# A change to a kernel

A Trainium2 kernel in Tile. Each change is traced through the code before it is run; then its result is given, and at the end why.

## The inputs

From the reference program:

~~~python
D_MODEL = 1024
BATCH = 1
SEQ = 1024
DEPTH = 2
N_META = 16
D_RNN = D_MODEL
LRU_HEADS = 16
LRU_HEAD_DIM = D_RNN // LRU_HEADS
CONV_A = 4
LRU_C = 8.0
D_CONV = D_MODEL
CONV_B = 3
N_GROUPS = 4
EXPERTS_PER_GROUP = 8
N_EXPERTS = N_GROUPS * EXPERTS_PER_GROUP
TOP_K = 2
D_EXPERT = D_MODEL // 2
BLK = 128
N_MIXERS = 2
N_A_LAYERS = (DEPTH + 1) // 2
N_B_LAYERS = DEPTH // 2
ALPHA = (2.0 * DEPTH) ** 0.25
BETA = (8.0 * DEPTH) ** -0.25
LN_EPS = 1e-5
kernel_name = "hybrid_rglru_shortconv_hmoe_deepnorm"
_drawn_inputs = setup_inputs
def setup_inputs(seed: int = 0) -> dict:
    key = jax.random.key(seed)
    ks = jax.random.split(key, 24)
    def nrm(k, shape, scale):
        return jax.random.normal(k, shape, jnp.float32) * scale
    u = jax.random.uniform(ks[10], (N_A_LAYERS, D_RNN), jnp.float32, 0.9, 0.999)
    a0 = u ** (1.0 / LRU_C)
    lru_lambda = jnp.log(a0) - jnp.log1p(-a0)
    return {
        "x": nrm(ks[0], (BATCH, SEQ, D_MODEL), 1.0),
        "meta_tokens": nrm(ks[1], (N_META, D_MODEL), 1.0),
        "lru_w_in": nrm(ks[2], (N_A_LAYERS, D_MODEL, 2 * D_RNN), D_MODEL ** -0.5),
        "lru_conv_w": nrm(ks[3], (N_A_LAYERS, CONV_A, D_RNN), CONV_A ** -0.5),
        "lru_conv_b": nrm(ks[4], (N_A_LAYERS, D_RNN), 0.01),
        "lru_w_a": nrm(ks[5], (N_A_LAYERS, LRU_HEADS, LRU_HEAD_DIM, LRU_HEAD_DIM), LRU_HEAD_DIM ** -0.5),
        "lru_b_a": nrm(ks[6], (N_A_LAYERS, D_RNN), 0.01),
        "lru_w_i": nrm(ks[7], (N_A_LAYERS, LRU_HEADS, LRU_HEAD_DIM, LRU_HEAD_DIM), LRU_HEAD_DIM ** -0.5),
        "lru_b_i": nrm(ks[8], (N_A_LAYERS, D_RNN), 0.01),
        "lru_lambda": lru_lambda,
        "lru_w_out": nrm(ks[9], (N_A_LAYERS, D_RNN, D_MODEL), BETA * D_RNN ** -0.5),
        "sc_w_in": nrm(ks[11], (N_B_LAYERS, D_MODEL, 3 * D_CONV), D_MODEL ** -0.5),
        "sc_conv_w": nrm(ks[12], (N_B_LAYERS, CONV_B, D_CONV), CONV_B ** -0.5),
        "sc_w_out": nrm(ks[13], (N_B_LAYERS, D_CONV, D_MODEL), BETA * D_CONV ** -0.5),
        "moe_w_group": nrm(ks[14], (DEPTH, D_MODEL, N_GROUPS), D_MODEL ** -0.5),
        "moe_b_group": nrm(ks[15], (DEPTH, N_GROUPS), 0.01),
        "moe_w_expert": nrm(ks[16], (DEPTH, D_MODEL, N_EXPERTS), D_MODEL ** -0.5),
        "moe_b_expert": nrm(ks[17], (DEPTH, N_GROUPS, EXPERTS_PER_GROUP), 0.01),
        "moe_w_gate": nrm(ks[18], (DEPTH, N_EXPERTS, D_MODEL, D_EXPERT), D_MODEL ** -0.5),
        "moe_w_up": nrm(ks[19], (DEPTH, N_EXPERTS, D_MODEL, D_EXPERT), D_MODEL ** -0.5),
        "moe_w_down": nrm(ks[20], (DEPTH, N_EXPERTS, D_EXPERT, D_MODEL), BETA * D_EXPERT ** -0.5),
        "ln_g": 1.0 + nrm(ks[21], (DEPTH, 2, D_MODEL), 0.02),
        "ln_b": nrm(ks[22], (DEPTH, 2, D_MODEL), 0.02),
    }
def setup_inputs(seed=0):
    import zlib
    import numpy as np
    out = dict(_drawn_inputs(seed))
    spreads = {}
    factors = {'meta_tokens': 2.791,
     'lru_conv_b': 3.072,
     'lru_b_a': 49.766,
     'lru_b_i': 52.925,
     'moe_b_group': 29.095,
     'moe_b_expert': 8.0}
    for name, (base, spread) in spreads.items():
        noise = np.random.default_rng([zlib.crc32(name.encode()), seed]).standard_normal(out[name].shape)
        drawn = base * np.exp(spread * noise) if base else spread * noise
        out[name] = __import__('jax').numpy.asarray(drawn.astype(out[name].dtype))
    for name, factor in factors.items():
        out[name] = (out[name] * factor).astype(out[name].dtype)
    return out
~~~

## The kernel

This version passes the check below. Parts that the changes do not touch are left out, as marked.

~~~python
import math
from contextlib import ExitStack
import concourse.bass as bass
import concourse.tile as tile
from concourse import mybir
from concourse.bass import ds
from concourse.masks import make_identity
from concourse._compat import with_exitstack
F32 = mybir.dt.float32
F32R = mybir.dt.float32r
BF = mybir.dt.bfloat16
I32 = mybir.dt.int32
AF = mybir.ActivationFunctionType
OP = mybir.AluOpType
AX = mybir.AxisListType
D = 1024
S = 1024
NM = 16
T = S + NM
KD = D // 128
NG = 4
NE = 32
F = 512
KF = F // 128
SLOT = 128
# ... lines 26 to 40 stand in the diff
@with_exitstack
def hybrid(ctx, tc, x, meta_tokens, lru_w_in, lru_conv_w, lru_conv_b, lru_w_a, lru_b_a, lru_w_i, lru_b_i,
           lru_lambda, lru_w_out, sc_w_in, sc_conv_w, sc_w_out, moe_w_group, moe_b_group, moe_w_expert,
           moe_b_expert, moe_w_gate, moe_w_up, moe_w_down, ln_g, ln_b, out, dbg=None, cap=SLOT, stop=None):
    nc = tc.nc
    dbg = dbg or {}
    NLV = -(-(S + 2) // SLOT) if cap == SLOT else -(-(S + 2 - cap) // SLOT) + 1
    NCOL = NLV * NE
    NOV = (2 * (S + 2)) // SLOT if cap == SLOT else 64
    cst = ctx.enter_context(tc.tile_pool(name="cst", bufs=1))
    pgs = ctx.enter_context(tc.tile_pool(name="pgs", bufs=1))
    sml = ctx.enter_context(tc.tile_pool(name="sml", bufs=2))
    psp = ctx.enter_context(tc.tile_pool(name="psp", bufs=1, space=bass.MemoryType.PSUM))
    drm = ctx.enter_context(tc.tile_pool(name="drm", bufs=1, space=bass.MemoryType.DRAM))
    ctx.enter_context(tc.manual_schedule())
    V, A, P, PE, SP = nc.vector, nc.scalar, nc.gpsimd, nc.tensor, nc.sync
# ... lines 57 to 59 left out
    def page(dt=F32, name="pg"):
        live[0] += 1
        assert live[0] <= NPAGES, f"{live[0]} pages at {name}"
        return pgs.tile([128, PAGE], dt, name=name, tag="pg", bufs=NPAGES)
    def free(*ts):
        live[0] -= len(ts)
    def bank(name="bk"):
        return psp.tile([128, 512], F32, name=name, tag="bk", bufs=8)
    def f(ap):
        return ap.bitcast(F32)
    def split(src, hi, lo, eng=V):
        A.activation(hi, src, AF.Copy)
        eng.tensor_tensor(lo, src, f(hi), op=OP.subtract)
# ... lines 73 to 77 left out
        items.append(dict(src=src, shape=shape))
# ... lines 79 to 100 left out
    so_it = [item(wrow(sc_w_out[0], 128 * c, 1), (1, D)) for c in range(KD)]
# ... lines 102 to 121 left out
    limit = [wo_it[-1] + 1]
    def pump(maxlive):
        while live[0] < maxlive and n_loaded[0] < limit[0]:
            load_next()
    def need(i, ahead=1, eng=V):
# ... lines 127 to 131 left out
    ident = cst.tile([128, 128], F32, name="ident")
# ... lines 133 to 146 left out
    yout = cst.tile([128, D], F32, name="yout")
# ... lines 148 to 150 left out
    for r0, src in ((0, lru_conv_w[0].rearrange("t (c p) -> (t c) p", p=128)),
# ... lines 152 to 158 left out
        P.dma_start(par_r[r0:r0 + src.shape[0]], src)
    for w, src in enumerate((ln_g, ln_b)):
        for l in range(2):
            r0 = 16 * w + 8 * l
            P.dma_start(par_r2[r0:r0 + 8], src[l, 0].rearrange("(c p) -> c p", p=128))
    par = cst.tile([128, 136], F32, name="par")
    hb2 = cst.tile([128, 2, KD], F32, name="hb2")
    ecst = cst.tile([128, KD], F32, name="ecst")
    V.memset(ecst, math.e)
# ... lines 168 to 174 stand in the diff
    iota32, iota32b, onef, vmask, pcol, lcol, thr = (cst.tile([128, n], F32, name=nm) for nm, n in
                                   (("iota32", NE), ("iota32b", NE), ("onef", NE), ("vmask", 1), ("pcol", 1), ("lcol", 1),
                                    ("thr", 16)))
    tri, ones, rank1 = (cst.tile([128, 128], BF, name=nm) for nm in ("tri", "ones", "rank1"))
    idcol = cst.tile([128, 11], BF, name="idcol")
    wsum = [cst.tile([128, NG + NE], F32, name=f"ws{l}") for l in range(2)]
    def load_gates():
        for t, w in zip(xg, (lru_w_a, lru_w_i)):
            P.memset(t[:, :D], 0.0)
            tv = t[:, :D].rearrange("p (c n) -> p c n", c=KD)
# ... lines 185 to 190 left out
    def small_constants():
        load_router(0)
        P.iota(iota32, pattern=[[1, NE]], base=0, channel_multiplier=0, allow_small_or_imprecise_dtypes=True)
        jp = yout[:, :128]
        P.iota(jp, pattern=[[1, 128]], base=0, channel_multiplier=-1, allow_small_or_imprecise_dtypes=True)
        V.memset(ones, 1.0)
        P.iota(rank1, pattern=[[1, 128]], base=1, channel_multiplier=0, allow_small_or_imprecise_dtypes=True)
# ... lines 198 to 200 left out
        P.iota(thr, pattern=[[SLOT, 16]], base=cap, channel_multiplier=0, allow_small_or_imprecise_dtypes=True)
        for l in range(2):
            rows = S + (2 if l == 0 else 0)
# ... lines 204 to 206 left out
            for w, st in ((0, 0), (1, rows)):
                if l == 0:
                    P.iota(ri[:, 0:1, :, w], pattern=[[0, 1], [st, 2]], base=S, channel_multiplier=1)
                o = 1 - l
                P.iota(ri[:, o:o + 8, :, w], pattern=[[128, 8], [st, 2]], base=0, channel_multiplier=1)
            recs.append(r)
            b = cst.tile([128, NG + NE], F32, name=f"rb{l}")
            bg, be = moe_b_group[l], moe_b_expert[l]
            P.dma_start(b[:, :NG], bass.AP(tensor=bg.tensor, offset=bg.offset, ap=[[0, 128], [1, NG]]))
            P.dma_start(b[:, NG:], bass.AP(tensor=be.tensor, offset=be.offset, ap=[[0, 128], [1, NE]]))
# ... lines 217 to 223 stand in the diff
        for l in range(2):
            for c0 in range(0, 4 * NCOL, 512):
                n = min(512, 4 * NCOL - c0)
                P.dma_start(tabs[l].rearrange("(s c) w -> s (c w)", s=SLOT)[:, c0:c0 + n], dumm[:, :n])
        free(dumm)
        for t in xg:
            P.memset(t, 0.0)
    def late_constants():
        jp = yout[:, :128]
        V.tensor_scalar(iota32b, iota32, 64.0, None, op0=OP.add)
# ... lines 234 to 239 left out
    def load_ln(l, n):
        for t, (key, w) in zip(xg, (("g", ln_g), ("b", ln_b))):
# ... lines 242 to 255 stand in the diff
    def ln_shift(d, n=128):
        nb = sml.tile([128, 1], F32, name="nb", bufs=6)
        V.scalar_tensor_tensor(nb[:n], d["mv"][:n, 0:1], -1.0, d["rs"][:n], op0=OP.mult, op1=OP.mult)
        d["nb"] = nb
    def ln_normal(s, d, n=128):
        ln_shift(d, n)
        A.activation(s[:n, :D], s[:n, :D], AF.Identity, bias=d["nb"][:n], scale=d["rs"][:n])
# ... lines 263 to 269 left out
    def transposes(src):
        bks = []
        for a in range(2):
            bk = bank("tr")
            for i in range(4):
                k = 4 * a + i
                PE.transpose(bk[:, 128 * i:128 * i + 128], src[:, 128 * k:128 * k + 128], ident)
            bks.append(bk)
# ... lines 278 to 283 stand in the diff
        v = hT[:, :D].rearrange("p (k n) -> p k n", k=KD)
        n = NG + NE
        for k in range(KD):
# ... lines 287 to 293 stand in the diff
            V.scalar_tensor_tensor(L[:, i], st["lg"][:, n * i:n * i + n], nrm[j]["rs"], L[:, i],
                                   op0=OP.mult, op1=OP.add)
        g4 = L[:, :, :NG]
        def bc(ap, w):
# ... lines 298 to 309 stand in the diff
            V.reciprocal(rg, rg)
            yield
            V.scalar_tensor_tensor(tg, tg, 1.0, rg, op0=OP.add, op1=OP.mult)
            yield
            V.tensor_reduce(sg, tg, axis=AX.X, op=OP.add)
            yield
            V.reciprocal(sg, sg)
            yield
        gates = gate_steps()
        V.tensor_reduce(gm, g4, axis=AX.X, op=OP.max)
        V.tensor_tensor(tg, g4, bc(gm, NG), op=OP.subtract)
        A.activation(tg, tg, AF.Tanh, scale=0.5)
        V.tensor_tensor(c4, g4, bc(gm, NG), op=OP.is_equal)
        V.scalar_tensor_tensor(c4, c4, -64.0, row(iota32b, NG), op0=OP.mult, op1=OP.add)
        V.tensor_reduce(gi, c4, axis=AX.X, op=OP.min)
        V.tensor_tensor(c4, row(iota32, NG), bc(gi, NG), op=OP.not_equal)
        V.scalar_tensor_tensor(em.rearrange("p m (g e) -> p m g e", g=NG), c4[:, :, :, None].to_broadcast(e4), -1e30,
                               L[:, :, NG:].rearrange("p m (g e) -> p m g e", g=NG), op0=OP.mult, op1=OP.add)
        for i in range(2):
# ... lines 329 to 333 left out
            else:
                V.tensor_tensor(dv[:, 0], vals[:, 0], vals[:, 1], op=OP.subtract)
                A.activation(dv[:, 1], dv[:, 0], AF.Tanh, scale=-0.5)
                A.activation(dv[:, 0], dv[:, 0], AF.Tanh, scale=0.5)
            V.scalar_tensor_tensor(tmp, tmp, -64.0, row(iota32b, NE), op0=OP.mult, op1=OP.add)
            next(gates, None)
            V.tensor_reduce(ix[:, i], tmp, axis=AX.X, op=OP.min)
            next(gates, None)
# ... lines 342 to 356 stand in the diff
    scat = []
    slot0 = [cst.tile([128, 1], F32, name=f"slot0{l}") for l in range(2)]
    row0 = cst.tile([128, 1], I32, name="row0")
    def route_send(l, m, pos, tiles, st, early, mid, late):
        oh, ix, M = st["oh"], st["ix"], st["M"]
        rk = bank("rk")
        prev = macc.get(l)
        for i in range(m):
            o = rk[:, NE * i:NE * i + NE]
            PE.matmul(o, tri, M[:, i], start=True, stop=prev is None and i == 0)
            for q in range(i):
# ... lines 368 to 374 stand in the diff
        acc = sm([NE], "macc", BF, bufs=2)
        parts = [M[:, i] for i in range(m)] + ([prev] if prev is not None else [])
        V.tensor_tensor(acc, parts[0], parts[1], op=OP.add)
        for p in parts[2:]:
            V.tensor_tensor(acc, acc, p, op=OP.add)
# ... lines 380 to 399 stand in the diff
            for i in range(2):
                P.memset(spacer, 0.0)
                dm = P.indirect_dma_start(out=tabs[l], out_offset=bass.IndirectOffsetOnAxis(ap=di[:n, i, t:t + 1], axis=0),
                                          in_=recs[l][:n, pos + t, i, :], in_offset=None)
                for o in scat:
                    tc.declare_no_dep(dm.ins, o.ins, reason="rows of other slots")
                scat.append(dm)
            if t == 0:
                late()
    def overflow_list(l):
# ... lines 410 to 421 stand in the diff
        V.tensor_copy(nn, cum[0:1, NE - 1:NE])
        V.tensor_tensor(jj, nb, cum, op=OP.subtract)
        V.tensor_scalar(jj, jj, pcol, None, op0=OP.add)
        V.tensor_tensor(m2, jj, nb, op=OP.is_lt)
        V.scalar_tensor_tensor(m1, jj, 0.0, m2, op0=OP.is_ge, op1=OP.mult)
        V.tensor_tensor(m2, m1, iota32, op=OP.mult)
        V.scalar_tensor_tensor(m1, jj, 1.0, m1, op0=OP.add, op1=OP.mult)
        V.tensor_reduce(el[:, 0:1], m2, axis=AX.X, op=OP.add)
        V.tensor_reduce(el[:, 1:2], m1, axis=AX.X, op=OP.add)
# ... lines 431 to 437 left out
    def gather0(l):
        rows = S + (2 if l == 0 else 0)
        P.indirect_dma_start(out=xg[0], out_offset=None, in_=hdr[l],
                             in_offset=bass.IndirectOffsetOnAxis(ap=row0, axis=0),
                             bounds_check=rows - 1, oob_is_err=False)
    def overflow(l, li, nn, rows):
        n = nc.values_load(nn[0:1, 0:1], min_val=0, max_val=NOV)
        with tc.For_i(0, n, 1) as i:
# ... lines 446 to 449 left out
            tbi = tb.bitcast(I32)
            og = xg[1]
            P.memset(og, 0.0)
            P.indirect_dma_start(out=og[:, :D], out_offset=None, in_=hdr[l],
                                 in_offset=bass.IndirectOffsetOnAxis(ap=tbi[:, 0:1], axis=0),
                                 bounds_check=rows - 1, oob_is_err=False)
# ... lines 456 to 475 left out
            hb, hT = hp[:, :F], hp[:, F:2 * F]
            A.activation(hb, gu[0], AF.Silu)
            V.tensor_tensor(hb, hb, gu[1], op=OP.mult)
            bk = bank("otr")
            for q in range(KF):
                PE.transpose(bk[:, 128 * q:128 * q + 128], hb[:, 128 * q:128 * q + 128], ident)
            V.tensor_copy(hT, bk)
            for q in range(KF):
                wv = wload(moe_w_down[l, ds(e, 1), 128 * q:128 * q + 128, :].rearrange("o p n -> p o n"), 1)
                for a in range(2):
                    PE.matmul(tb2[a], hT[:, 128 * q:128 * q + 128], wv[:, 0, 512 * a:512 * a + 512],
# ... lines 487 to 496 stand in the diff
            P.indirect_dma_start(out=xg[e % 2], out_offset=None, in_=hdr[l],
                                 in_offset=bass.IndirectOffsetOnAxis(ap=tv[:, e, 0:1], axis=0),
                                 bounds_check=rows - 1, oob_is_err=False)
        def xpose(e):
            xh, xl = page(F32R, "xh"), page(F32R, "xl")
            for a, bk in enumerate(transposes(xg[e % 2])):
# ... lines 503 to 518 left out
        HB = {}
        def act(e, gb, ub):
            hb = sm([F], "hb")
            A.activation(hb, gb, AF.Silu)
            V.tensor_tensor(hb, hb, ub, op=OP.mult)
            HB[e] = hb
        def hpose(e):
            bk = bank("htr")
            hb = HB.pop(e)
            for q in range(KF):
                PE.transpose(bk[:, 128 * q:128 * q + 128], hb[:, 128 * q:128 * q + 128], ident)
# ... lines 530 to 536 stand in the diff
            yb = [bank("yb") for _ in range(2)]
            for q in range(KF):
                it = need(down_it[l, e][q], LEAD)
                sl = slice(128 * q, 128 * q + 128)
                for st, w in ((hh, "h"), (hl, "h"), (hh, "l")):
                    for a in range(2):
                        PE.matmul(yb[a], st[:, sl], it[w][:, 0, 512 * a:512 * a + 512],
                                  start=q == 0 and st is hh and w == "h", stop=q == KF - 1 and w == "l")
                drop(down_it[l, e][q])
                pump(room)
            free(hp)
            y = yout
# ... lines 549 to 559 stand in the diff
        gather(1)
        xpose(0)
        gather(2)
        pump(room)
        for e in range(NE + 1):
            if e < NE:
                gb = bank("gb")
# ... lines 567 to 573 left out
            if e < NE:
                if e + 1 < NE:
                    xpose(e + 1)
                    if e + 3 < NE:
                        gather(e + 3)
# ... lines 579 to 588 stand in the diff
        cols = [par[:, c0 + 8 * l:c0 + 8 * l + 8] for c0 in (104, 120)]
        for i, c_ in enumerate(cols):
            t = page(name="gb")
# ... lines 592 to 594 left out
            bk = bank("rb")[:, :n]
            for k in range(KD):
                PE.matmul(bk, v[:, k], wr[:, k, :], start=k == 0, stop=k == KD - 1)
# ... lines 598 to 606 left out
    def out_proj(l, gp, its, resid, cuts, last_chunk, upto):
        UNIT = 0.22
        seq = sum(BLOCKS[l], [])
        todo, clk, cnt = [], [0.0], [0]
        gs, res, nrm, hts, st, ys = {}, {}, {}, {}, {}, {}
# ... lines 612 to 629 left out
        def s1(j, halves=range(2)):
            for a in halves:
                sl = slice(512 * a, 512 * a + 512)
                V.scalar_tensor_tensor(res[j][:, sl], res[j][:, sl], ALPHA, ys[j][a], op0=OP.mult, op1=OP.add)
        def s2(j):
            nrm[j] = {}
            ln_stats(res[j], nrm[j])
        def s3(j):
            ln_normal(res[j], nrm[j])
            ln_affine(res[j], res[j], P, P)
            if j != seq[-1]:
# ... lines 641 to 647 stand in the diff
                hts[j] = page(name="hTr")
            for a in halves:
                bk = bank("tr")
                for i in range(4):
                    k = 4 * a + i
                    PE.transpose(bk[:, 128 * i:128 * i + 128], res[j][:, 128 * k:128 * k + 128], ident)
                A.activation(hts[j][:, 512 * a:512 * a + 512], bk, AF.Copy)
        def lg(j):
            r = group[j]
            route_logits(l, len(r), r.index(j), hts[j], st.setdefault(r[0], {}))
            free(hts[j])
# ... lines 659 to 665 stand in the diff
            for q, c_ in enumerate((j, 9, 10)):
                PE.matmul(ids, H, idcol[:, c_:c_ + 1], start=beg and q == 0, stop=end and q == 2)
        def send(r):
            hs, ids = {}, {}
            def put(i):
                hs[i] = slots(q0_[0], i)
            def take(i):
                o = bank("ids")[:, :1]
                rows(hs[i], r[i], o, True, True)
# ... lines 675 to 775 left out
        pump(OUT_LIVE + 3)
        run(1e9)
        over[l] = overflow_list(l)
        scat.clear()
# ... lines 780 to 843 stand in the diff
                V.scalar_tensor_tensor(order[j][:, sl], order[j][:, sl], st[j]["mv"][:, 0:1], lnp["g"][:, sl],
                                       op0=OP.subtract, op1=OP.mult)
            for h in range(2):
                sl = slice(512 * h, 512 * h + 512)
# ... lines 848 to 854 stand in the diff
    def x_group(g, mid=None):
# ... lines 856 to 858 left out
        for k in range(KD):
            bk = bank("xtr")
            for j, n, t0 in mem:
                PE.transpose(bk[:, t0 - lo_:t0 - lo_ + n], xt[j][:n, 128 * k:128 * k + 128], ident[:n, :n])
# ... lines 863 to 865 left out
        for j, _, _ in mem:
# ... lines 867 to 885 left out
        P.tensor_tensor(w2, ecst, w1, op=OP.pow)
        V.tensor_scalar(w1, w2, 2.0, None, op0=OP.add)
        V.reciprocal(w1, w1)
        V.tensor_tensor(w1, w1, w2, op=OP.mult)
        V.tensor_tensor(w2, w1, w1, op=OP.mult)
# ... lines 891 to 894 left out
        V.tensor_tensor(w3, w3, w1, op=OP.mult)
        V.tensor_scalar(w1, lam, -1.0, 0.0, op0=OP.mult, op1=OP.max)
        V.scalar_tensor_tensor(w3, w3, 2.0, w1, op0=OP.mult, op1=OP.add)
        V.tensor_scalar(w1, w3, 2.0, None, op0=OP.mult)
# ... lines 899 to 929 left out
    def lru_gate(c, b0, ch, cl):
# ... lines 931 to 933 left out
        for st, mv in ((wh, ch), (wh, cl), (wl, ch)):
# ... lines 935 to 938 left out
        dst = page(name="gate")
# ... lines 940 to 1006 left out
    for c in range(KD):
# ... lines 1008 to 1011 left out
        for _ in range(min(c, 2)):
            next(small, None)
        xc, r = cv[0], lru_gate(c, 0, *cv[1:])
        if c + 2 == KD:
            gi = lru_gate(c, 1, *cv[1:])
# ... lines 1017 to 1028 left out
        gi = lru_gate(c, 1, *cv[1:])
        cv = ncv
        drain(lru_gelu(*u1), lru_scan(c, xc, ou1[0], r, gi, d_, q_))
# ... lines 1032 to 1036 left out
    def last_chunk():
# ... lines 1038 to 1040 left out
        r, gi = (lru_gate(c, i, *cv[1:]) for i in range(2))
# ... lines 1042 to 1049 left out
    def resid0(j, r):
        if j == META:
            SP.dma_start(r[:2, :D], meta_tokens[NM - 2:NM, :])
            SP.dma_start(r[2:128, :D], x[0, 0:126, :])
        else:
            SP.dma_start(r[:, :D], x[0, 128 * j:128 * j + 128, :])
    out_proj(0, gp, wo_it, resid0, [768, 896, D], last_chunk, sc_it[1][0] + 1)
    if "h1" in dbg:
        SP.dma_start(dbg["h1"], hdr[0])
        SP.dma_start(dbg["tab0"], tabs[0])
# ... lines 1060 to 1075 stand in the diff
    MEM = [[META, 0, 1], [2, 3, 4], [5, 6, 7]]
    seq = sum(MEM, [])
    hh = [page(F32R, "hTh") for _ in range(KD)]
    hl = [page(F32R, "hTl") for _ in range(KD)]
    LAG = 5
    def h_group(g, ws, bks):
        lo_, hi_ = GRP[g]
        def products(k):
            for it, bk in zip(ws, bks):
# ... lines 1085 to 1100 left out
        if META in MEM[g]:
# ... lines 1102 to 1129 left out
    def sc_gate(c, bks):
        zc = zt.pop(c)
        for j in range(8):
            if c == 0:
                gp[j] = page(name="g")
            g = next(i for i, m in enumerate(MEM) if j in m)
            o = 2 + 128 * j - GRP[g][0]
            V.tensor_tensor(gp[j][:, 128 * c:128 * c + 128], zc[:, 128 * j:128 * j + 128], bks[g][:, o:o + 128],
                            op=OP.mult)
# ... lines 1139 to 1147 stand in the diff
        bks = [bank("ip") for _ in first]
        yield from h_group(g, ws, bks)
        for (c, q), bk in zip(first, bks):
            sc_evac(c, q, g, bk)
            yield True
    parts = []
    def step(n):
# ... lines 1155 to 1177 stand in the diff
        drop(sc_it[c][q])
    load_router(1)
    small = router(1)
    for c in range(KD):
        for q in range(3):
            if (c, q) not in first:
                b_ = [bank("ip") for _ in GRP]
# ... lines 1185 to 1193 left out
            if stores:
                h_store(stores.pop(0))
        if c == KD - 1:
            free(*hh, *hl)
        else:
            for _ in sc_gate(c, b_):
                pass
    def resid1(j, r):
# ... lines 1202 to 1209 stand in the diff
            affine(j, dst)
            free(order[j])
            return
        h = page(name="h")
# ... lines 1214 to 1229 stand in the diff
            last(j - 2)
_INS = ['x', 'meta_tokens', 'lru_w_in', 'lru_conv_w', 'lru_conv_b', 'lru_w_a', 'lru_b_a', 'lru_w_i', 'lru_b_i',
# ... lines 1232 to 1234 left out
def kernel(**inputs):
# ... lines 1236 to 1242 left out
    for name in _INS:
        a = _np.ascontiguousarray(inputs[name])
        arrays[f"in_{name}_dram"] = a
        args.append(nc.dram_tensor(f"in_{name}_dram", a.shape, _mybir.dt.from_np(a.dtype), kind="ExternalInput").ap())
    for i, (shape, dtype) in enumerate(_OUTS):
        dt = _mybir.dt.from_np(_np.dtype(dtype))
        args.append(nc.dram_tensor(f"out_{i}_dram", shape, dt, kind="ExternalOutput").ap())
# ... lines 1250 to 1253 left out
~~~

## The check

Each version is built for the chip and then run in the instruction-level simulator with its race detector on. The run must end, and the outputs must be finite and agree with the reference within bounds. A version can fail by a data race, a semaphore race, a deadlock, NaN or inf, wrong values, a read of memory that it has not written, or a refusal by the build. The simulator fills memory that was never written with NaN and refuses most reads of bytes that still belong to an earlier tile. Tile gives a tile its slot at its first write; tiles of one tag take their slots in the order in which the code first writes them, while other ready work may be reordered; a deadlock over slots is found when the kernel is built.

## Change 1, to the kernel above

~~~diff
--- before.py
+++ after.py
@@ -26,15 +26,12 @@
 ALPHA = math.sqrt(2.0)
 EPS = 1e-5
 PAGE = 1040
-NPAGES = 45
+NPAGES = 46
 SPARE = 7
 BIG = 1 << 20
 META = 8
 BLOCKS = [[[META, 0, 1], [2], [3], [4], [5], [6], [7]], [[0, 1, 2], [3], [4], [5], [6], [7]]]
 ROUTES = [[[META, 0, 1], [2, 3], [4, 5], [6, 7]], [[0, 1, 2], [3, 4, 5], [6, 7]]]
-AHEAD_H = [[META, 0, 1, 2, 3], range(8)]
-RESIDUALS = [(0, 1), (0, 1, 2)]
-PAIRS = [(0, 1), range(8)]
 DIRECT = (6, 7)
 G0 = math.sqrt(2.0 / math.pi)
 G1 = G0 * 0.044715
@@ -168,7 +165,7 @@
     mhalf = cst.tile([128, 1], F32, name="mhalf")
     V.memset(mhalf, -0.5)
     gw = {}
-    recs, rbias, tabs, hdr, ysd = [], [], [], [], []
+    recs, rbias, tabs, hdr, hsum = [], [], [], [], []
     wr = cst.tile([128, KD, NG + NE], F32, name="wr")
     tab = cst.tile([128, NE, 4], F32, name="tab")
     h2d = drm.tile([S, D], F32, name="h2d")
@@ -217,7 +214,7 @@
             rbias.append(b)
             tabs.append(drm.tile([SLOT * NCOL, 4], F32, name=f"tab{l}"))
             hdr.append(drm.tile([rows, D], F32, name=f"hd{l}"))
-            ysd.append(drm.tile([2 * rows, D], F32, name=f"ys{l}"))
+            hsum.append(drm.tile([rows, D], F32, name=f"hs{l}"))
         dumm = page(name="dumm")
         P.memset(dumm[:, :512].bitcast(I32), BIG)
         P.memset(dumm[:, :512].rearrange("p (a w) -> p a w", w=4)[:, :, 2:4], 0.0)
@@ -242,14 +239,14 @@
             src = w[l, n]
             SP.dma_start(t, bass.AP(tensor=src.tensor, offset=src.offset, ap=[[0, 128], [1, D]]))
             lnp[key] = t
-    def ln_stats(s, dst, n=128):
+    def ln_stats(s, dst, n=128, eps=EPS):
         st = sml.tile([128, 2, 6], F32, name="bnst", bufs=3)
         for i in range(2):
-            V.bn_stats(st[:n, i], s[i][:n] if isinstance(s, list) else s[:n, 512 * i:512 * i + 512])
+            V.bn_stats(st[:n, i], s[:n, 512 * i:512 * i + 512])
         mv = sml.tile([128, 2], F32, name="bnmv", bufs=4)
         V.bn_aggr(mv[:n], st[:n])
         ve = sml.tile([128, 1], F32, name="ve", bufs=4)
-        V.tensor_scalar(ve[:n], mv[:n, 1:2], EPS, None, op0=OP.add)
+        V.tensor_scalar(ve[:n], mv[:n, 1:2], eps, None, op0=OP.add)
         rs = sml.tile([128, 1], F32, name="rs", bufs=6)
         P.tensor_tensor(rs[:n], ve[:n], mhalf[:n], op=OP.pow)
         dst["mv"], dst["rs"] = mv, rs
@@ -278,6 +275,20 @@
         return bks
     def sm(shape, name, dt=F32, bufs=1):
         return sml.tile([128] + shape, dt, name=name, bufs=bufs)
+    scr_at, scr_top, scr_n = {}, [0], {}
+    def scr(shape, name, dt=F32, bufs=1):
+        n = math.prod(shape) * (2 if dt == BF else 4) // 4
+        if name not in scr_at:
+            scr_at[name] = (scr_top[0], n)
+            scr_top[0] += n * bufs
+        o, w = scr_at[name]
+        assert n <= w and scr_top[0] <= D
+        i = scr_n[name] = (scr_n.get(name, -1) + 1) % bufs
+        ap = yout[:, o + i * w:o + i * w + n]
+        if dt != F32:
+            ap = ap.bitcast(dt)
+        dims = "abc"[:len(shape)]
+        return ap.rearrange(f"p ({' '.join(dims)}) -> p {' '.join(dims)}", **dict(zip(dims, shape)))
     def route_logits(l, m, i, hT, st):
         if i == 0:
             st["lg"] = bank("lg")
@@ -287,7 +298,7 @@
             PE.matmul(st["lg"][:, n * i:n * i + n], v[:, k], wr[:, k, :], start=k == 0, stop=k == KD - 1)
     def route_pick(l, m, pos, tiles, nrm, st):
         n = NG + NE
-        L = sm([m, n], "L")
+        L = scr([m, n], "L")
         for i, j in enumerate(tiles):
             V.scalar_tensor_tensor(L[:, i], wsum[l], nrm[j]["nb"], rbias[l], op0=OP.mult, op1=OP.add)
         for i, j in enumerate(tiles):
@@ -298,12 +309,12 @@
             return ap[:, :, None].to_broadcast([128, m, w])
         def row(ap, w):
             return ap[:, None, :w].to_broadcast([128, m, w])
-        gm, gi, sg = sm([m], "gm"), sm([m], "gi"), sm([m], "sg")
-        tg, c4, rg = sm([m, NG], "tg"), sm([m, NG], "c4"), sm([m, NG], "rg")
-        em, tmp = sm([m, NE], "em"), sm([m, NE], "tmp")
+        gm, gi, sg = scr([m], "gm"), scr([m], "gi"), scr([m], "sg")
+        tg, c4, rg = scr([m, NG], "tg"), scr([m, NG], "c4"), scr([m, NG], "rg")
+        em, tmp = scr([m, NE], "em"), scr([m, NE], "tmp")
         e4 = [128, m, NG, NE // NG]
-        vals, dv = sm([2, m], "vals"), sm([2, m], "dv")
-        oh, ix = sm([2, m, NE], "oh", bufs=2), sm([2, m], "ix", bufs=2)
+        vals, dv = scr([2, m], "vals"), scr([2, m], "dv")
+        oh, ix = scr([2, m, NE], "oh", bufs=2), scr([2, m], "ix", bufs=2)
         def gate_steps():
             V.tensor_scalar(rg, tg, -1.0, 1.0, op0=OP.mult, op1=OP.add)
             yield
@@ -342,15 +353,15 @@
             V.tensor_tensor(oh[:, i], row(iota32, NE), bc(ix[:, i], NE), op=OP.is_equal)
             if i == 0:
                 V.scalar_tensor_tensor(em, oh[:, 0], -3e30, em, op0=OP.mult, op1=OP.add)
-        M = sm([m, NE], "M", BF, bufs=2)
+        M = scr([m, NE], "M", BF, bufs=2)
         V.tensor_tensor(M, oh[:, 0], oh[:, 1], op=OP.add)
         if META in tiles:
             i = tiles.index(META)
             V.tensor_scalar(M[:, i], M[:, i], vmask, None, op0=OP.mult)
-        m0 = sm([m], "m0", bufs=2)
+        m0 = scr([m], "m0", bufs=2)
         V.tensor_copy(m0, M[:, :, 0])
         st.update(M=M, m0=m0)
-        V.tensor_scalar(dv, dv, 0.5, 0.5, op0=OP.mult, op1=OP.add)
+        V.tensor_scalar(dv, dv, 0.5 / ALPHA, 0.5 / ALPHA, op0=OP.mult, op1=OP.add)
         V.tensor_tensor(recs[l][:, pos:pos + m, :, 2].rearrange("p m i -> p i m"), dv,
                         sg[:, None, :].to_broadcast([128, 2, m]), op=OP.mult)
         st.update(oh=oh, ix=ix)
@@ -368,7 +379,7 @@
                 PE.matmul(o, ones, M[:, q], start=False, stop=prev is None and q == i - 1)
             if prev is not None:
                 PE.matmul(o, ones, prev, start=False, stop=True)
-        q0 = sm([m], "q0", bufs=2)
+        q0 = scr([m], "q0", bufs=2)
         V.scalar_tensor_tensor(q0, rk[:, :NE * m].rearrange("p (m e) -> p m e", m=m)[:, :, 0], 1.0, st["m0"],
                                op0=OP.add, op1=OP.mult)
         early(q0)
@@ -380,20 +391,20 @@
         macc[l] = acc
         V.tensor_tensor(oh, oh, rk[:, None, :m * NE].rearrange("p i (m e) -> p i m e", m=m)
                         .to_broadcast([128, 2, m, NE]), op=OP.mult)
-        r2 = sm([2, m], "r2")
+        r2 = scr([2, m], "r2")
         V.tensor_reduce(r2, oh, axis=AX.X, op=OP.add)
         mid(q0)
-        lq = sm([m, NE], "tmp").rearrange("p m (i q) -> p i m q", i=2)
+        lq = scr([m, NE], "tmp").rearrange("p m (i q) -> p i m q", i=2)
         V.tensor_tensor(lq, r2[:, :, :, None].to_broadcast([128, 2, m, 16]),
                         thr[:, None, None, :].to_broadcast([128, 2, m, 16]), op=OP.is_ge)
-        lv = sm([2, m], "lv")
+        lv = scr([2, m], "lv")
         V.tensor_reduce(lv, lq, axis=AX.X, op=OP.add)
         if cap != SLOT:
             ge = sm([2, m], "gec")
             V.tensor_scalar(ge, lv, 1.0, float(SLOT - cap), op0=OP.is_ge, op1=OP.mult)
             V.tensor_tensor(r2, r2, ge, op=OP.add)
         V.scalar_tensor_tensor(r2, r2, float(NCOL), ix, op0=OP.mult, op1=OP.add)
-        di = sm([2, m], "di", I32, bufs=2)
+        di = scr([2, m], "di", I32, bufs=2)
         V.scalar_tensor_tensor(di, lv, float(NE - SLOT * NCOL), r2, op0=OP.mult, op1=OP.add)
         for t, j in enumerate(tiles):
             n = 2 if j == META else 128
@@ -410,12 +421,12 @@
         ps = bank("cnt")
         cnt, nbp, tp = ps[:, :NE], ps[:, NE:2 * NE], ps[0:1, 2 * NE:2 * NE + 2 * NOV].rearrange("p (a b) -> p a b", a=2)
         PE.matmul(cnt, ones, macc[l], start=True, stop=True)
-        lev = sm([NE], "olev", BF)
+        lev = scr([NE], "olev", BF)
         V.tensor_scalar(lev, cnt, lcol, None, op0=OP.is_gt)
         PE.matmul(nbp, ones, lev, start=True, stop=True)
-        ov = sm([5, NE], "oh", bufs=2)
+        ov = scr([5, NE], "oh", bufs=2)
         nb, cum, jj, m1, m2 = (ov[:, i] for i in range(5))
-        el = sm([2], "oel")
+        el = scr([2], "oel")
         V.tensor_copy(nb, nbp)
         V.tensor_tensor_scan(cum, onef, nb, 0.0, op0=OP.mult, op1=OP.add)
         nn = cst.tile([1, 1], I32, name=f"nn{l}")
@@ -487,10 +498,11 @@
                               start=q == 0, stop=q == KF - 1)
             for a in range(2):
                 V.tensor_scalar(og[:, 512 * a:512 * a + 512], tb2[a], tb[:, 2:3], None, op0=OP.mult)
-            P.indirect_dma_start(out=ysd[l], out_offset=bass.IndirectOffsetOnAxis(ap=tbi[:, 1:2], axis=0),
-                                 in_=og[:, :D], in_offset=None, bounds_check=2 * rows - 1, oob_is_err=False)
+            P.indirect_dma_start(out=hsum[l], out_offset=bass.IndirectOffsetOnAxis(ap=tbi[:, 0:1], axis=0),
+                                 in_=og[:, :D], in_offset=None, bounds_check=rows - 1, oob_is_err=False,
+                                 compute_op=OP.add)
             free(xT, hp, ow[1])
-    def moe(l, rows, ahead, before):
+    def moe(l, rows):
         tv = tab.bitcast(I32)
         X = {}
         def gather(e):
@@ -530,7 +542,6 @@
             hp = page(F32R, "hp")
             split(bk, hp[:, :F], hp[:, F:2 * F])
             HB[e] = hp
-        ysc = []
         def down(e):
             hp = HB.pop(e)
             hh, hl = hp[:, :F], hp[:, F:2 * F]
@@ -549,11 +560,9 @@
             for a in range(2):
                 A.activation(y[:, 512 * a:512 * a + 512], yb[a], AF.Copy, scale=tab[:, e, 2:3])
             P.memset(spacer, 0.0)
-            st = P.indirect_dma_start(out=ysd[l], out_offset=bass.IndirectOffsetOnAxis(ap=tv[:, e, 1:2], axis=0),
-                                      in_=y[:, :D], in_offset=None, bounds_check=2 * rows - 1, oob_is_err=False)
-            for o in ysc:
-                tc.declare_no_dep(st.ins, o.ins, reason="rows of other slots")
-            ysc.append(st)
+            P.indirect_dma_start(out=hsum[l], out_offset=bass.IndirectOffsetOnAxis(ap=tv[:, e, 0:1], axis=0),
+                                 in_=y[:, :D], in_offset=None, bounds_check=rows - 1, oob_is_err=False,
+                                 compute_op=OP.add)
         need(gate_it[l, 0][0], 1)
         SP.dma_start(tab.rearrange("p e w -> p (e w)"),
                      tabs[l].rearrange("(s c) w -> s (c w)", s=SLOT)[:, :NE * 4])
@@ -579,10 +588,7 @@
                 ub = bank("ub")
                 proj(e, up_it[l, e], ub)
                 free(*X.pop(e))
-                if e == NE - 1:
-                    ahead()
                 act(e, gb, ub)
-        before()
         overflow(l, *over[l], rows)
     def router(l):
         n = NG + NE
@@ -641,7 +647,8 @@
                 store(j, P)
         def store(j, eng):
             n = 2 if j == META else 128
-            eng.dma_start(hdr[l][128 * j:128 * j + n, :], res[j][:n, :D])
+            for dst in (hdr[l], hsum[l]):
+                eng.dma_start(dst[128 * j:128 * j + n, :], res[j][:n, :D])
             free(res[j])
         def tr(j, halves=range(2)):
             if j not in hts:
@@ -659,7 +666,7 @@
         def pick(r):
             route_pick(l, len(r), seq.index(r[0]), r, nrm, st[r[0]])
         def slots(q0, i):
-            H = sm([128], "H", BF)
+            H = scr([128], "H", BF)
             V.tensor_scalar(H, rank1, q0[:, i:i + 1], None, op0=OP.is_equal)
             return H
         def rows(H, j, ids, beg, end):
@@ -780,64 +787,17 @@
         pump(NPAGES - SPARE)
     def nrow(j):
         return 2 if j == META else 128
-    def load_h(l, j):
-        t = page(name="hres")
-        SP.dma_start(t[:nrow(j), :D], hdr[l][128 * j:128 * j + nrow(j), :])
-        return t
     def combine(l, order):
-        rows = S + (2 if l == 0 else 0)
-        y, st = {}, {}
-        alpha = sm([F], "hb")[:, :128]
-        V.tensor_scalar(alpha, ident, ALPHA, None, op0=OP.mult)
+        st = {}
         def load(j):
             n = nrow(j)
-            y[j] = [page(name="cy") for _ in range(2)]
-            for q in range(2):
-                SP.dma_start(y[j][q][:n, :D], ysd[l][q * rows + 128 * j:q * rows + 128 * j + n, :])
-            if j not in order:
-                order[j] = load_h(l, j)
-        def residual(j):
-            n = nrow(j)
-            st[j] = [bank("cb") for _ in range(2)]
-            for h in range(2):
-                PE.matmul(st[j][h][:n], alpha[:n, :n], order[j][:n, 512 * h:512 * h + 512], start=True, stop=False)
-        def pair(j):
-            n = nrow(j)
-            a, b = (t[:n, :D] for t in y[j])
-            if j in PAIRS[l]:
-                new = j not in st
-                if new:
-                    st[j] = [bank("cb") for _ in range(2)]
-                for q, t in enumerate((a, b)):
-                    for h in range(2):
-                        PE.matmul(st[j][h][:n], ident[:n, :n], t[:, 512 * h:512 * h + 512], start=new and q == 0,
-                                  stop=q == 1)
-            else:
-                P.tensor_tensor(a, a, b, op=OP.add)
-            free(y[j][1])
-        def add(j):
-            n = nrow(j)
-            s = order[j][:n, :D]
-            src = [s[:, :512], s[:, 512:]]
-            if j in RESIDUALS[l]:
-                src = [t[:n] for t in st[j]]
-            elif j in PAIRS[l]:
-                for t, p in zip(src, st[j]):
-                    V.scalar_tensor_tensor(t, t, ALPHA, p[:n], op0=OP.mult, op1=OP.add)
-            else:
-                V.scalar_tensor_tensor(s, s, ALPHA, y[j][0][:n, :D], op0=OP.mult, op1=OP.add)
-            free(y[j][0])
-            st[j] = {"src": src}
-            ln_stats(src, st[j], n)
+            order[j] = page(name="hy")
+            SP.dma_start(order[j][:n, :D], hsum[l][128 * j:128 * j + n, :])
+        def stats(j):
+            st[j] = {}
+            ln_stats(order[j], st[j], nrow(j), EPS / ALPHA ** 2)
         def norm(j):
-            n = nrow(j)
-            if j not in RESIDUALS[l]:
-                ln_normal(order[j], st[j], n)
-                return
-            ln_shift(st[j], n)
-            for h in range(2):
-                A.activation(order[j][:n, 512 * h:512 * h + 512], st[j]["src"][h], AF.Identity, bias=st[j]["nb"][:n],
-                             scale=st[j]["rs"][:n])
+            ln_normal(order[j], st[j], nrow(j))
         def affine(j, dst):
             for h in range(2):
                 sl = slice(512 * h, 512 * h + 512)
@@ -848,7 +808,7 @@
                 V.scalar_tensor_tensor(order[j][:, sl], order[j][:, sl], st[j]["rs"], lnp["b"][:, sl],
                                        op0=OP.mult, op1=OP.add)
                 SP.dma_start(dst[:, sl], order[j][:, sl])
-        return load, pair, add, norm, affine, residual
+        return load, stats, norm, affine
     GRP = [(0, 272), (272, 656), (656, 1040)]
     xh = [page(F32R, "xTh") for _ in range(KD)]
     xl = [page(F32R, "xTl") for _ in range(KD)]
@@ -1060,16 +1020,9 @@
     if stop == "mixA":
         return
     order = {}
-    def ahead(l):
-        order.update((j, load_h(l, j)) for j in AHEAD_H[l])
-    comb = []
-    def before(l):
-        comb.append(combine(l, order))
-        for j in RESIDUALS[l][:1]:
-            comb[-1][-1](j)
-    moe(0, S + 2, lambda: ahead(0), lambda: before(0))
+    moe(0, S + 2)
     if "ys0" in dbg:
-        SP.dma_start(dbg["ys0"], ysd[0])
+        SP.dma_start(dbg["ys0"], hsum[0])
     if stop == "moe0":
         return
     GRP = [(0, 258), (258, 642), (642, 1026)]
@@ -1139,9 +1092,7 @@
             if j % 3 == 2:
                 yield True
         free(zc)
-    load, pair, add, norm, _, residual = comb.pop()
-    for j in RESIDUALS[0][1:]:
-        residual(j)
+    load, stats, norm, _ = combine(0, order)
     first = [(0, 0), (0, 1), (1, 0)]
     ws = [need(sc_it[c][q], 0) for c, q in first]
     def h_part(g):
@@ -1155,23 +1106,18 @@
         for _ in range(n):
             if parts and next(parts[0], None) is None:
                 parts.pop(0)
-    AHEAD = 4
-    for i in range(len(seq) + 3):
-        for q in (range(AHEAD) if i == 0 else [i + AHEAD - 1]):
-            if q < len(seq):
-                load(seq[q])
+    for j in seq:
+        load(j)
+    for i in range(len(seq) + 1):
         if i < len(seq):
-            pair(seq[i])
-        if 2 <= i < len(seq) + 2:
-            add(seq[i - 2])
+            stats(seq[i])
         step(5)
-        if i >= 3:
-            norm(seq[i - 3])
-        if i >= len(seq):
-            limit[0] = so_it[-1] + 1
-            pump(NPAGES - 8)
-        if i >= 5 and i % 3 == 2:
+        if i:
+            norm(seq[i - 1])
+        if i and i % 3 == 0:
             parts.append(h_part(i // 3 - 1))
+    limit[0] = so_it[-1] + 1
+    pump(NPAGES - 8)
     step(99)
     load_ln(0, 1)
     for c, q in first:
@@ -1202,8 +1148,8 @@
         SP.dma_start(r[:, :D], h2d[128 * j:128 * j + 128, :])
     out_proj(1, gp, so_it, resid1, [896, D], lambda: [sc_gate(KD - 1, b_)], len(items))
     order = {}
-    moe(1, S, lambda: ahead(1), lambda: before(1))
-    load, pair, add, norm, affine, residual = comb.pop()
+    moe(1, S)
+    load, stats, norm, affine = combine(1, order)
     def last(j):
         dst = out[0, 128 * j:128 * j + 128, :]
         if j in DIRECT:
@@ -1214,16 +1160,13 @@
         ln_affine(order[j], h, V, P)
         SP.dma_start(dst, h[:, :D])
         free(order[j], h)
-    for j in RESIDUALS[1][1:]:
-        residual(j)
     for j in range(8):
         load(j)
         if j == 1:
             load_ln(1, 1)
     for j in range(10):
         if j < 8:
-            pair(j)
-            add(j)
+            stats(j)
         if 1 <= j <= 8 and j - 1 not in DIRECT:
             norm(j - 1)
         if j >= 2:
~~~

### Trace

1. Hunks in the diff's order.
- `NPAGES` 45 to 46; three lists removed.
- `ysd` [2*rows, D] becomes `hsum` [rows, D] in DRAM.
- `ln_stats` gains `eps` and loses the list source.
- New `scr` carves routing scratch out of `yout` (128 x 1024 fp32).
- `route_pick`, `route_send`, `overflow_list` and `slots` use `scr` in place of `sm`.
- Gate scale becomes `0.5 / ALPHA`.
- Overflow and expert scatters become accumulates into `hsum` at column 0; the `declare_no_dep` between scatters goes.
- `store` writes `hdr` and `hsum`.
- `combine` shrinks to load, stats, norm, affine; both callers are rewritten, and `ahead`/`before` go.

2. Does `scr` fit in D = 1024 words? The first group in both layers has m = 3, so each name gets its largest size first. Words: L 108; gm, gi, sg 9; tg, c4, rg 36; em, tmp 192; vals, dv 12; oh 2 x 192 = 384; ix 12; M 2 x 48 = 96; m0 6; q0 6; H 64; r2 6; lv 6; di 12; olev 16; oel 2. The sum is 967. `assert n <= w and scr_top[0] <= D` holds. `ov` [5, 32] = 160 fits the 192 of "oh", and "tmp" in `route_send` is 96 again. With m = 2, n is smaller but the stride stays w. Offsets are whole words, so the BF and I32 bitcasts are aligned.

3. SBUF: one more page costs 1040 x 4 = 4160 bytes per partition. The tiles removed held 967 x 4 = 3868 bytes. Rounding each old tile up to 32 bytes adds: L 16; gm, gi, sg 60; tg, c4, rg 48; vals, dv 16; ix 16; m0, q0 80; r2, lv 16; di 16; oel 24. That is 292, so 4160 bytes come free. With that 32-byte padding the pool total is unchanged.

4. Can rotating scratch overwrite a live value? Buffer counts per name are those of the old tiles (oh, ix, M, m0, q0, di two, the rest one). With every engine's order pinned by `manual_schedule`, the old form would have been refused had VectorE read an old tile after VectorE's first write of the tile that takes its slot, so for the one-buffer names each value's last VectorE read comes before its reuse in code order, and for the two-buffer names it likely does; the reads on the other engines are likely as early. The new accesses are ordinary overlaps inside one tile, and Tile orders them by access history. The DMA reading `di[:n, i, t:t + 1]` is among those accesses.

5. Other users of `yout` in the printed lines: `jp = yout[:, :128]` is written in `small_constants` and taken again in `late_constants`, which writes `iota32b`. `route_pick` reads `iota32b`, so late_constants precedes the first `scr` write. `down` writes `y = yout` only in `moe`, after `overflow_list`. Is `el` still needed then? `overflow` takes `li, nn`; `nn` is its own cst tile, and the PSUM area `tp` on partition 0 is sized 2 x NOV, a list transposed out of `el`. The lines building `li` are left out; nothing printed has it alias `el`. Persistent `macc` stays in `sm`.

6. Are the accumulates ordered? The Trainium skill's DMA page warns that an accumulate reads and later writes its destination, and any write between is lost. Scatter e and scatter e+1 both name `out=hsum[l]`; with the exemption deleted, Tile holds each for the previous one's completion. Trips: e = 0 follows the stores to `hsum`; e = 15 follows 14; e = 31 follows 30; then the loop, whose back edge is a drain and a full barrier. `load` reads `hsum` afterwards, a tracked read after write.

7. That page also says indices within one accumulating DMA must be unique. Record word 0 comes from `ri[..., w]` with `(0, 0)`: step st = 0, so both choices carry the token row. A token's two experts differ (`-3e30` masks the first), so within one expert's 128 slots each token occurs once. Empty slots hold `BIG` = 1048576 and exceed `rows - 1`, so they are dropped. META rows are S and S+1, inside S+2. The accumulate is issued on P, the one queue that page allows, and it is fp32 to fp32 with no cast.

8. Is `hsum` written before the first add? `store` loops over `(hdr[l], hsum[l])`, covering every row that `hdr` gets from it; the store of `seq[-1]` is in left-out lines but is presumably the same function. The gathers read `hdr`, untouched by the adds, so experts see the original h.

9. Values: hsum = h + moe/ALPHA. Mean and variance scale by 1/ALPHA and 1/ALPHA², and `EPS / ALPHA ** 2` makes the normalised result identical. The weight appears once, as `scale=tab[:, e, 2:3]` or `tb[:, 2:3]`, so the division is applied once on both routes. `affine` uses the same `mv` and `rs`. The other `ln_stats` caller, `s2`, keeps the default EPS.

10. Layer 0 tail: seq has 9 entries. i = 0: stats(seq0). i = 3: norm(seq2), then part 0 is queued, with its three members normalised. i = 6 and 9 queue parts 1 and 2; norm(seq8) comes before the queueing at i = 9. Steps before the pump: i = 4..9, 30 in all; formerly parts arrived at 5, 8, 11 and 30 steps came before the last pump. `rs` has 6 buffers and `bnmv` 4, against a lag of one or two.

11. Pages: the old code held up to 9 `hres` plus several pairs of `cy`; now there are 9 `hy`. The pump target moves with NPAGES, 38 of 46 against 37 of 45. Could an item of two pages land on 39 where the old one landed on 37? The page count per item and the later allocations are left out; the printed lines show no overrun, though one page of margin stays unknown. A slot waits for the last access, read or write, of the tile that held it, and the printed lines show no cycle.

12. Layer 1 tail: 8 loads; j = 0 stats; j = 5 stats(5), norm(4), last(3); j = 8 last(6) through `affine`, whose stats ran at j = 6; j = 9 last(7). No removed name survives in a printed line.

13. Weighing: the riskiest new access is the accumulating scatter at `tv[:, e, 0:1]`; it closes by the removed `declare_no_dep` and by token uniqueness per expert. The leftover doubts are page margin and the unseen lines around `li`. The forecast is a pass.

Verdict before the run: it passes the check (chance of passing: 82 in 100).

### Result

The version passed the check.

## Why change 1 passed

A near version produced NaN or inf:

~~~text
NonfiniteError: ys0_565 has 2048 nan elements, 100%
~~~

From that version to this one (the hunks that bear on the fault; 10 others are left out):

~~~diff
--- before.py
+++ after.py
@@ -169,5 +166,5 @@
     V.memset(mhalf, -0.5)
     gw = {}
-    recs, rbias, tabs, hdr, ysd = [], [], [], [], []
+    recs, rbias, tabs, hdr, hsum = [], [], [], [], []
     wr = cst.tile([128, KD, NG + NE], F32, name="wr")
     tab = cst.tile([128, NE, 4], F32, name="tab")
@@ -218,5 +215,5 @@
             tabs.append(drm.tile([SLOT * NCOL, 4], F32, name=f"tab{l}"))
             hdr.append(drm.tile([rows, D], F32, name=f"hd{l}"))
-            ysd.append(drm.tile([2 * rows, D], F32, name=f"ys{l}"))
+            hsum.append(drm.tile([rows, D], F32, name=f"hs{l}"))
         dumm = page(name="dumm")
         P.memset(dumm[:, :512].bitcast(I32), BIG)
@@ -365,5 +362,5 @@
         V.tensor_copy(m0, M[:, :, 0])
         st.update(M=M, m0=m0)
-        V.tensor_scalar(dv, dv, 0.5, 0.5, op0=OP.mult, op1=OP.add)
+        V.tensor_scalar(dv, dv, 0.5 / ALPHA, 0.5 / ALPHA, op0=OP.mult, op1=OP.add)
         V.tensor_tensor(recs[l][:, pos:pos + m, :, 2].rearrange("p m i -> p i m"), dv,
                         sg[:, None, :].to_broadcast([128, 2, m]), op=OP.mult)
@@ -502,8 +499,9 @@
             for a in range(2):
                 V.tensor_scalar(og[:, 512 * a:512 * a + 512], tb2[a], tb[:, 2:3], None, op0=OP.mult)
-            P.indirect_dma_start(out=ysd[l], out_offset=bass.IndirectOffsetOnAxis(ap=tbi[:, 1:2], axis=0),
-                                 in_=og[:, :D], in_offset=None, bounds_check=2 * rows - 1, oob_is_err=False, compute_op=OP.add)
+            P.indirect_dma_start(out=hsum[l], out_offset=bass.IndirectOffsetOnAxis(ap=tbi[:, 0:1], axis=0),
+                                 in_=og[:, :D], in_offset=None, bounds_check=rows - 1, oob_is_err=False,
+                                 compute_op=OP.add)
             free(xT, hp, ow[1])
-    def moe(l, rows, ahead, before):
+    def moe(l, rows):
         tv = tab.bitcast(I32)
         X = {}
@@ -545,5 +543,4 @@
             split(bk, hp[:, :F], hp[:, F:2 * F])
             HB[e] = hp
-        ysc = []
         def down(e):
             hp = HB.pop(e)
@@ -564,9 +561,7 @@
                 A.activation(y[:, 512 * a:512 * a + 512], yb[a], AF.Copy, scale=tab[:, e, 2:3])
             P.memset(spacer, 0.0)
-            st = P.indirect_dma_start(out=ysd[l], out_offset=bass.IndirectOffsetOnAxis(ap=tv[:, e, 1:2], axis=0),
-                                      in_=y[:, :D], in_offset=None, bounds_check=2 * rows - 1, oob_is_err=False, compute_op=OP.add)
-            for o in ysc:
-                tc.declare_no_dep(st.ins, o.ins, reason="rows of other slots")
-            ysc.append(st)
+            P.indirect_dma_start(out=hsum[l], out_offset=bass.IndirectOffsetOnAxis(ap=tv[:, e, 0:1], axis=0),
+                                 in_=y[:, :D], in_offset=None, bounds_check=rows - 1, oob_is_err=False,
+                                 compute_op=OP.add)
         need(gate_it[l, 0][0], 1)
         SP.dma_start(tab.rearrange("p e w -> p (e w)"),
@@ -656,5 +648,6 @@
         def store(j, eng):
             n = 2 if j == META else 128
-            eng.dma_start(hdr[l][128 * j:128 * j + n, :], res[j][:n, :D])
+            for dst in (hdr[l], hsum[l]):
+                eng.dma_start(dst[128 * j:128 * j + n, :], res[j][:n, :D])
             free(res[j])
         def tr(j, halves=range(2)):
@@ -795,62 +788,15 @@
     def nrow(j):
         return 2 if j == META else 128
-    def load_h(l, j):
-        t = page(name="hres")
-        SP.dma_start(t[:nrow(j), :D], hdr[l][128 * j:128 * j + nrow(j), :])
-        return t
     def combine(l, order):
-        rows = S + (2 if l == 0 else 0)
-        y, st = {}, {}
-        alpha = sm([F], "hb")[:, :128]
-        V.tensor_scalar(alpha, ident, ALPHA, None, op0=OP.mult)
+        st = {}
         def load(j):
             n = nrow(j)
-            y[j] = [page(name="cy") for _ in range(2)]
-            for q in range(2):
-                SP.dma_start(y[j][q][:n, :D], ysd[l][q * rows + 128 * j:q * rows + 128 * j + n, :])
-            if j not in order:
-                order[j] = load_h(l, j)
-        def residual(j):
-            n = nrow(j)
-            st[j] = [bank("cb") for _ in range(2)]
-            for h in range(2):
-                PE.matmul(st[j][h][:n], alpha[:n, :n], order[j][:n, 512 * h:512 * h + 512], start=True, stop=False)
-        def pair(j):
-            n = nrow(j)
-            a, b = (t[:n, :D] for t in y[j])
-            if j in PAIRS[l]:
-                new = j not in st
-                if new:
-                    st[j] = [bank("cb") for _ in range(2)]
-                for q, t in enumerate((a, b)):
-                    for h in range(2):
-                        PE.matmul(st[j][h][:n], ident[:n, :n], t[:, 512 * h:512 * h + 512], start=new and q == 0,
-                                  stop=q == 1)
-            else:
-                P.tensor_tensor(a, a, b, op=OP.add)
-            free(y[j][1])
-        def add(j):
-            n = nrow(j)
-            s = order[j][:n, :D]
-            src = [s[:, :512], s[:, 512:]]
-            if j in RESIDUALS[l]:
-                src = [t[:n] for t in st[j]]
-            elif j in PAIRS[l]:
-                for t, p in zip(src, st[j]):
-                    V.scalar_tensor_tensor(t, t, ALPHA, p[:n], op0=OP.mult, op1=OP.add)
-            else:
-                V.scalar_tensor_tensor(s, s, ALPHA, y[j][0][:n, :D], op0=OP.mult, op1=OP.add)
-            free(y[j][0])
-            st[j] = {"src": src}
-            ln_stats(src, st[j], n)
+            order[j] = page(name="hy")
+            SP.dma_start(order[j][:n, :D], hsum[l][128 * j:128 * j + n, :])
+        def stats(j):
+            st[j] = {}
+            ln_stats(order[j], st[j], nrow(j), EPS / ALPHA ** 2)
         def norm(j):
-            n = nrow(j)
-            if j not in RESIDUALS[l]:
-                ln_normal(order[j], st[j], n)
-                return
-            ln_shift(st[j], n)
-            for h in range(2):
-                A.activation(order[j][:n, 512 * h:512 * h + 512], st[j]["src"][h], AF.Identity, bias=st[j]["nb"][:n],
-                             scale=st[j]["rs"][:n])
+            ln_normal(order[j], st[j], nrow(j))
         def affine(j, dst):
             for h in range(2):
~~~

The easiest place to break is the destination of the accumulating scatter, because `compute_op=OP.add` reads it before writing. The DMA page of the Trainium skill states this: an accumulate reads its destination and writes it later. The checker fills unwritten memory with NaN, and NaN plus a value is NaN.

The near version already had `compute_op=OP.add`, but with `out=ysd[l]`. No printed line writes `ysd` before the first scatter. Its layer-0 tile is named `ys{l}`, matching `ys0_565` in the message, all 2048 reported elements NaN. The message names no instruction; 2048 is two rows of 1024, exactly what the near version's `load` in `combine` reads first, for META, so that read likely met the NaN which the accumulating scatters had left in place.

This version points both scatters at `hsum[l]`. The line that keeps it right is in `store`: `for dst in (hdr[l], hsum[l]):`, which puts the residual there first. What is added onto is then h, as `0.5 / ALPHA` and `EPS / ALPHA ** 2` require.

Two further lines hold it. Column `0:1` addresses the token row, so a token's two experts really sum. The `declare_no_dep` loop is gone, so Tile orders each read-modify-write behind the one before; the same skill page says a write landing in between is lost. On a chip the near version would likely add onto stale DRAM; not run.

The trace in hindsight. Step 8 decided it: `hsum` is written by `store` before the first add, exactly what the near version lacked for `ysd`. Steps 6 and 7 close the other two accumulate risks, ordering and repeated indices.

Recounted: scratch 967 words; 3868 + 292 = 4160 bytes; 30 steps before the pump; targets 38 and 39 of 46.

Step 8 presumed that the unseen store of `seq[-1]` uses the same function, and step 5 took `li` from left-out lines. Step 11 left the page margin open. The pass settles for the checker that the build's page assertion held and that no unwritten row of `hsum` spoiled an output.

To carry over. When a plain scatter becomes an accumulating one, find who writes every destination row before the first add, and check that exemptions declared between scatters that can name the same row are gone and that indices within one DMA are unique.
